# A change to a kernel

A Trainium2 kernel in raw Bass for eight cores. Each change is traced through the code before it is run; then its result is given, and at the end why.

## The inputs

From the reference program:

~~~python
D_MODEL = 1024
BATCH = 8
SEQ = 4096
DEPTH = 1
CHUNK = 64
N_LEFT_CHUNKS = 8
BAND = (N_LEFT_CHUNKS + 1) * CHUNK
D_MIX = D_MODEL
D_ATTN = D_MIX // 2
HEAD_DIM = 64
N_HEADS = D_ATTN // HEAD_DIM
D_POOL = D_MIX - D_ATTN
POOL_WINDOWS = (2, 4, 8, 16)
N_POOL_GROUPS = len(POOL_WINDOWS)
POOL_GROUP_DIM = D_POOL // N_POOL_GROUPS
REL_CLIP = 128
N_REL = 2 * REL_CLIP + 1
D_FF = 2816
D_IN = 3 * D_ATTN + D_POOL
EPS = 1e-6
NEG_INF = -1e30
def setup_inputs(seed: int = 0) -> dict:
    key = jax.random.key(seed)
    ks = jax.random.split(key, 20)
    f32 = jnp.float32
    L = DEPTH
    def nrm(k, shape, fan_in):
        return jax.random.normal(k, shape, f32) * fan_in ** -0.5
    def gain(k, shape):
        return 1.0 + 0.1 * jax.random.normal(k, shape, f32)
    return {
        "x": jax.random.normal(ks[0], (BATCH, SEQ, D_MODEL), f32),
        "ffn1_norm": gain(ks[1], (L, D_MODEL)),
        "ffn1_w_gate": nrm(ks[2], (L, D_MODEL, D_FF), D_MODEL),
        "ffn1_w_up": nrm(ks[3], (L, D_MODEL, D_FF), D_MODEL),
        "ffn1_w_down": nrm(ks[4], (L, D_FF, D_MODEL), D_FF),
        "mix_norm": gain(ks[5], (L, D_MODEL)),
        "w_in": nrm(ks[6], (L, D_MODEL, D_IN), D_MODEL),
        "q_norm": gain(ks[7], (L, HEAD_DIM)),
        "k_norm": gain(ks[8], (L, HEAD_DIM)),
        "rel_bias": 0.5 * jax.random.normal(ks[9], (L, N_HEADS, N_REL), f32),
        "pool_w": nrm(ks[10], (L, N_POOL_GROUPS, POOL_GROUP_DIM, POOL_GROUP_DIM), POOL_GROUP_DIM),
        "pool_scale": gain(ks[11], (L, D_POOL)),
        "w_out": nrm(ks[12], (L, D_MIX, D_MODEL), D_MIX),
        "ffn2_norm": gain(ks[13], (L, D_MODEL)),
        "ffn2_w_gate": nrm(ks[14], (L, D_MODEL, D_FF), D_MODEL),
        "ffn2_w_up": nrm(ks[15], (L, D_MODEL, D_FF), D_MODEL),
        "ffn2_w_down": nrm(ks[16], (L, D_FF, D_MODEL), D_FF),
        "final_norm": gain(ks[17], (L, D_MODEL)),
    }
~~~

## The kernel

This version passes the check below. Parts that the changes do not touch are left out, as marked.

~~~python
import numpy as np
from contextlib import ExitStack
import concourse.bass as bass
import concourse.mybir as mybir
from concourse.bass_utils import run_bass_kernel_spmd
F32 = mybir.dt.float32
BF16 = mybir.dt.bfloat16
ALU = mybir.AluOpType
AF = mybir.ActivationFunctionType
AX = mybir.AxisListType
D = 1024
DFF = 2816
NFC = DFF // 128
NDC = D // 128
T = 512
NR = 5
EPS = 1e-6
POOL_W = (2, 4, 8, 16)
G1, GM, G2, GF, QG, KG, PSC = 0, 8, 16, 24, 32, 33, 34
GCOL = {"N1": G1, "NM": GM, "N2": G2, "NF": GF}
MASKED = -30000.0
N_REL = 257
COLS = {"g1": 4096, "d1": 2816, "in": 4096, "out": 4096, "g2": 4096, "d2": 2816}
HELD = 6
def stages(NT):
    out = [dict(kind="NX", norm=("N1", 0))]
    out.append(dict(kind="GU", f=1, t=0, fin=[], sq=[(("N1", 1), 10)]))
    out.append(dict(kind="D", f=1, t=0, norm=("N1", 1)))
    out.append(dict(kind="GU", f=1, t=1, fin=[(("NM", 0), 2)], sq=[]))
    out.append(dict(kind="P", t=0, norm=None))
    out.append(dict(kind="DA", f=1, t=1, a=0, norm=None, hold=True))
    out.append(dict(kind="W", t=0))
    out.append(dict(kind="DT", f=1, t=1, norm=("N2", 0)))
    for i in range(1, NT):
        more = i + 1 < NT
        fin, sq = [(("NM", i), 2)], [(("N1", i + 1), 10)] if more else []
        if i == 1:
            fin, sq = [(("NM", 1), 9)], [(("NM", 1), 0), (("N1", 2), 13)]
        out.append(dict(kind="GU", f=2, t=i - 1, fin=fin, sq=sq))
        out.append(dict(kind="P", t=i, norm=("N1", i + 1) if more else None))
        out.append(dict(kind="DA", f=2, t=i - 1, a=i, norm=("N1", i + 1) if more else None, hold=not more))
        if more:
            out.append(dict(kind="GU", f=1, t=i + 1, fin=[(("NF", i - 1), 2)], sq=[]))
            out.append(dict(kind="W", t=i))
            out.append(dict(kind="D", f=1, t=i + 1, norm=("N2", i)))
        else:
            out.append(dict(kind="W", t=i))
            out.append(dict(kind="DT", f=2, t=i - 1, norm=("N2", i)))
            out.append(dict(kind="GU", f=2, t=i, fin=[(("NF", i - 1), 9)], sq=[(("NF", i - 1), 0)]))
            out.append(dict(kind="D", f=2, t=i, norm=None))
    out.append(dict(kind="NX", norm=("NF", NT - 1)))
    return out
def build_program(S):
    NT = S // T
    nc = bass.Bass("TRN2", target_bir_lowering=False, dynamic_dma_scratch_size=8192)
    dt = nc.dram_tensor
    x_h = dt("x", [NT, 128, NDC * T], F32, kind="ExternalInput").ap()
    w_h = {
        "g1": dt("wgu1", [11, 128, 4096], F32, kind="ExternalInput").ap(),
# ... lines 60 to 65 left out
    poolw_h = dt("poolw", [128, 512], F32, kind="ExternalInput").ap()
    prm_h = dt("prm", [128, 48], F32, kind="ExternalInput").ap()
    cb_h = dt("cb", [128, 128], F32, kind="ExternalInput").ap()
    invc_h = dt("invc", [128, 64], F32, kind="ExternalInput").ap()
    bias_h = dt("biasT", [128, 8 * 320], F32, kind="ExternalInput").ap()
    rows_h = dt("rows", [128, 136 + 8 * N_REL], F32, kind="ExternalInput").ap()
    y_h = dt("y", [NT, 128, NDC * T], F32, kind="ExternalOutput").ap()
    plan = stages(NT)
    norm_no, h_slot, h_reader = {}, {}, {}
    gu_no, d_no = {}, {}
    units, first_unit = [], {}
    n_gu = n_d = 0
    for s_, st_ in enumerate(plan):
# ... lines 79 to 102 left out
        if k == "W":
            units += [("out", u) for u in range(2)]
            norm_no[("N2", st_["t"])] = len(norm_no)
    h_before, last = {}, {}
    for nm in sorted((n for n in norm_no if n[0] != "NF"), key=norm_no.get):
        h_slot[nm] = len(h_slot) % 2
        h_before[nm] = last.get(h_slot[nm])
        last[h_slot[nm]] = nm
    landed = {n: 16 * (n // NR + 1) for n in range(len(units))}
    def a_units(i):
        return 16 if i == 0 else 20
    def a_base(i):
        return 0 if i == 0 else 16 + 20 * (i - 1)
    def a_unit(i, n):
        per = a_units(i) // 4
        return n // per, (4, 0, 1, 2, 3)[n % per]
    def pair_end(i, n):
        return n % (a_units(i) // 4) == a_units(i) // 4 - 1
    def d_groups(i):
        if i == 0:
            return [19 if n % 4 == 0 else 4 for n in range(16)] + [8]
        if i == NT - 1:
            return [15 if n % 5 == 0 else 4 for n in range(20)] + [8]
        return [20 if n % 5 == 0 else 5 for n in range(20)] + [16]
    def chunks_done(i, n):
        g = d_groups(i)
        return range(sum(g[:n]) // NFC, sum(g[:n + 1]) // NFC)
    with ExitStack() as es:
        E = es.enter_context
        sb = lambda name, shape, dtype: E(nc.sbuf_tensor(name, shape, dtype))
        wr = sb("wr", [128, NR, 4096], BF16)
        xt = sb("xt", [128, 3, NDC, T], F32)
        hT = sb("hT", [128, 2, NDC, T], BF16)
        hid = sb("hid", [128, NFC, T], BF16)
        kT = sb("kT", [128, 4, 2 * T], BF16)
        V = sb("V", [128, 8, 4, 3, 64], BF16)
        qn = sb("qn", [128, 4, T], BF16)
        tab = sb("tab", [128, 8, 320], F32)
        PT = sb("PT", [128, 4, 2, T], BF16)
        ub = sb("ub", [128, 2, 16 + T], F32)
        tails = sb("tails", [128, 4, 16], F32)
        ptmp = sb("ptmp", [128, 2, 16 + T], F32)
        ptmp2 = sb("ptmp2", [128, 16], F32)
        apT = sb("apT", [128, 8, T], BF16)
        sg = sb("sg", [128, 2, T], F32)
        nsq = sb("nsq", [128, 2, T], F32)
        nacc = sb("nacc", [128, 2, T], F32)
        rstd = sb("rstd", [128, 2, T], F32)
        sq = sb("sq", [128, 2, T], BF16)
        rr = sb("rr", [128, 2, T], F32)
        prm = sb("prm_s", [128, 48], F32)
        epsc = sb("epsc", [128, 2], F32)
        onesf = sb("onesf", [128, 128], F32)
        bdiag = sb("bdiag", [128, 128], BF16)
        poolw = sb("poolw_s", [128, 4, 128], BF16)
        invc = sb("invc_s", [128, 4, 16], F32)
        gd = sb("gd", [128, 8], F32)
        ps = E(nc.psum_tensor("ps", [128, 4096], F32))
        rows = xt[:, 2].rearrange("p c t -> p (c t)")[:, 0:136 + 8 * N_REL]
        sem = lambda name: E(nc.semaphore(name))
        s_prm, s_c, s_c16 = sem("prm"), sem("const"), sem("const16")
        s_w0 = sem("w0_first")
        s_w = [sem(f"w{s}") for s in range(NR)]
        s_x0 = [sem(f"x0_{c}") for c in range(4)]
        s_x = [sem(f"x{b}") for b in range(3)]
        s_y = [sem(f"y{b}") for b in range(3)]
        p_gate, p_up, p_down = sem("p_gate"), sem("p_up"), sem("p_down")
        p_u, p_qk, p_ones, p_v, p_pool = sem("p_u"), sem("p_qk"), sem("p_ones"), sem("p_v"), sem("p_pool")
        p_s, p_pv, p_out, p_sum = sem("p_s"), sem("p_pv"), sem("p_out"), sem("p_sum")
        a_silu, a_u, a_sq, a_ln, a_rr = sem("a_silu"), sem("a_u"), sem("a_sq"), sem("a_ln"), sem("a_rr")
        a_v, a_pool, a_exp, a_dln, a_den = sem("a_v"), sem("a_pool"), sem("a_exp"), sem("a_dln"), sem("a_den")
        a_nsq, a_nln, a_rstd = sem("a_nsq"), sem("a_nln"), sem("a_rstd")
        v_set, v_guard = sem("v_set"), sem("v_guard")
        g_set = sem("g_set")
        v_hid, v_res, v_mres = sem("v_hid"), sem("v_res"), sem("v_mres")
        v_add, v_h = sem("v_add"), sem("v_h")
        v_tree, v_dT, v_qk, v_bias, v_o = sem("v_tree"), sem("v_dT"), sem("v_qk"), sem("v_bias"), sem("v_o")
        block = E(nc.Block())
        bank = lambda b: ps[:, b * 512:(b + 1) * 512]
        SETUP = 4
        TREE = (2, 3, 4, 5)
        def wslot(n, cols):
            return wr[:, n % NR, 0:cols]
        def w_sem(n):
            return s_w[n % NR]
        def freed(n):
            s_ = max(s for s in first_unit if first_unit[s] <= n and plan[s]["kind"] not in ("NX",))
            st_, k = plan[s_], n - first_unit[s_]
            if st_["kind"] == "GU":
                return p_up, 22 * gu_no[s_] + 2 * k + 2
            if st_["kind"] in ("D", "DA"):
                return p_down, 8 * d_no[s_] + k + 1
            if st_["kind"] == "DT":
                return p_down, 8 * d_no[s_] + HELD + k + 1
            if st_["kind"] == "P":
                return ((p_u, 4 * st_["t"] + 4), (p_qk, 8 * st_["t"] + 4), (p_qk, 8 * st_["t"] + 8),
                        (p_v, 4 * st_["t"] + 4))[k]
            return p_out, 8 * st_["t"] + 4 * k + 4
        def h_done(nm):
            kind, k = h_reader[nm]
            return (p_up, 22 * k + 22) if kind == "GU" else (p_v, 4 * k + 4)
        def tensor_program(e):
            def token_sums(nm):
                q = norm_no[nm]
                e.wait_ge(v_add, 7 * q + 7)
                if q >= 1:
                    e.wait_ge(a_nln, q)
                e.matmul(bank(7), lhsT=onesf[:], rhs=nacc[:, q % 2, :], start=True, stop=True).then_inc(p_sum, 1)
            def gate_up(s_, st_):
                g, n0 = gu_no[s_], first_unit[s_]
                nm = ("N1" if st_["f"] == 1 else "N2", st_["t"])
                h, q = hT[:, h_slot[nm]], norm_no[nm]
                before = plan[s_ - 1]["kind"]
                if before not in ("NX", "DT"):
                    e.wait_ge(v_h, 8 * q + 8)
                prev_d = [d for s, d in d_no.items() if s < s_]
                prev_a = [p["a"] for p in plan[:s_] if p["kind"] == "DA"]
                j0 = 0
                if before == "NX":
                    w = wslot(n0, 4096).rearrange("p (m c f) -> p m c f", m=2, c=NDC)
                    e.wait_ge(s_w0, 16)
                    for c in range(NDC):
                        if c == NDC // 2:
                            e.wait_ge(w_sem(n0), landed[n0])
                        e.wait_ge(v_h, 8 * q + c + 1)
                        for j in range(2):
                            ins = e.matmul(bank(j), lhsT=w[:, 0, c, j * 128:j * 128 + 128], rhs=h[:, c, :], start=(c == 0),
                                           stop=(c == NDC - 1))
                            if c == NDC - 1:
                                ins.then_inc(p_gate, 1)
                            ins = e.matmul(bank(2 + j), lhsT=w[:, 1, c, j * 128:j * 128 + 128], rhs=h[:, c, :],
                                           start=(c == 0), stop=(c == NDC - 1))
                            if c == NDC - 1:
                                ins.then_inc(p_up, 1)
                    j0 = 2
                for j in range(j0, NFC):
                    n = n0 + j // 2
                    w = wslot(n, 4096).rearrange("p (m c f) -> p m c f", m=2, c=NDC)
                    lo = (j % 2) * 128
                    if j >= 2:
                        e.wait_ge(a_silu, 22 * g + j - 1)
                    elif prev_d:
                        e.wait_ge(v_res, 8 * max(prev_d) + 7 + j)
                    if j % 2 == 0:
                        e.wait_ge(w_sem(n), landed[n])
                    for c in range(NDC):
                        if j == 0 and before == "DT":
                            e.wait_ge(v_h, 8 * q + c + 1)
                        ins = e.matmul(bank(j % 2), lhsT=w[:, 0, c, lo:lo + 128], rhs=h[:, c, :], start=(c == 0),
                                       stop=(c == NDC - 1))
                    ins.then_inc(p_gate, 1)
                    if j >= 2:
                        e.wait_ge(v_hid, 22 * g + j - 1)
                    elif prev_a:
                        e.wait_ge(v_o, 8 * max(prev_a) + 7 + j)
                    for c in range(NDC):
                        ins = e.matmul(bank(2 + j % 2), lhsT=w[:, 1, c, lo:lo + 128], rhs=h[:, c, :], start=(c == 0),
                                       stop=(c == NDC - 1))
                    ins.then_inc(p_up, 1)
                    for fin, j1 in st_["fin"]:
                        if j == j1:
                            token_sums(fin)
# ... lines 265 to 280 left out
            def down(s_, st_):
                for m in range(8 * NFC):
                    down_mm(s_, m)
                    if m == NFC + 10 and st_["norm"] is not None:
                        token_sums(st_["norm"])
            def down_held(s_, st_):
                for m in range(HELD * NFC, 8 * NFC):
                    down_mm(s_, m)
                    if m == HELD * NFC + 14:
                        token_sums(st_["norm"])
            def projections(s_, st_):
                i, n0 = st_["t"], first_unit[s_]
                nm = ("NM", i)
                if i == 0:
                    e.wait_ge(s_c16, 32)
                    e.wait_ge(g_set, 1)
                h = hT[:, h_slot[nm]]
                e.wait_ge(v_h, 8 * norm_no[nm] + 8)
                g = max(gu_no[s] for s in gu_no if s < s_)
                for fu in range(4):
# ... lines 301 to 316 left out
                def head_sums(r):
                    if r >= 2:
                        e.wait_ge(a_ln, 8 * i + r - 1)
                    elif r == 1 and st_["norm"] is not None:
                        e.wait_ge(a_nln, norm_no[st_["norm"]] + 1)
                    e.wait_ge(a_sq, 8 * i + r + 1)
                    e.matmul(bank(6 + r % 2), lhsT=bdiag[:], rhs=sq[:, r % 2, :], start=True, stop=True).then_inc(p_ones, 1)
                for fq in range(8):
                    n = n0 + 1 + fq // 4
# ... lines 326 to 339 left out
                for ts in range(4):
# ... lines 341 to 355 left out
                    e.matmul(bank(6 + ts % 2), lhsT=poolw[:, ts, :], rhs=apT[:, 4 + ts, :], start=True,
                             stop=True).then_inc(p_pool, 1)
            def score_blocks(i, b):
                own, prev = i % 2, (i + 1) % 2
                if b == 4:
                    return [(own, 0, 0, 512)]
                if b == 3:
                    return [(prev, 3, 0, 512)]
                out = [(own, b + 1, (b + 1) * 128, 512)]
                return out if i == 0 else [(prev, b, 0, (b + 1) * 128)] + out
# ... lines 366 to 382 left out
            def weighted(i, n):
# ... lines 384 to 386 left out
                for half in range(2):
                    if b == 4 and hp > 0:
                        e.wait_ge(v_o, 8 * i + 2 * hp - 1 + half)
                    for m, (par, r, lo, hi) in enumerate(blocks):
                        v = V[:, 4 * par + r, hp].rearrange("p k d -> p (k d)")
                        ins = e.matmul(bank(2 + half)[:, lo:hi], lhsT=v[:, half * 64:half * 64 + 128],
                                       rhs=PT[:, n % 4, half, lo:hi], start=(b == 4),
                                       stop=(pair_end(i, n) and m == len(blocks) - 1), skip_group_check=True)
                ins.then_inc(p_pv, 1)
            def down_attention(s_, st_):
# ... lines 397 to 399 left out
                for n, size in enumerate(d_groups(i)):
                    for k in range(size):
                        if n == 0 and k == 6:
                            scores(i, 0)
                            scores(i, 1)
# ... lines 405 to 410 left out
            def out_projection(s_, st_):
                i, n0 = st_["t"], first_unit[s_]
                e.wait_ge(v_o, 8 * i + 6)
                e.wait_ge(a_pool, 4 * i + 4)
                def out_mm(dc, fc, first, last):
                    w = wslot(n0 + dc // 4, 4096).rearrange("p (k c f) -> p k c f", k=4, c=8)
                    ins = e.matmul(bank(4 + dc % 3), lhsT=w[:, dc % 4, fc, :], rhs=apT[:, fc, :], start=first, stop=last)
                    if last:
                        ins.then_inc(p_out, 1)
                e.wait_ge(w_sem(n0), landed[n0])
                for dc in range(2):
                    for fc in (4, 5, 6, 7, 0, 1, 2):
                        out_mm(dc, fc, fc == 4, False)
                e.wait_ge(v_o, 8 * i + 8)
                for dc in range(2):
                    out_mm(dc, 3, False, True)
                for dc in range(2, NDC):
                    if dc == 4:
                        e.wait_ge(w_sem(n0 + 1), landed[n0 + 1])
                    if dc >= 3:
                        e.wait_ge(v_mres, 8 * i + dc - 2)
                    for fc in range(8):
                        out_mm(dc, fc, fc == 0, fc == 7)
            e.wait_ge(v_set, 2)
            for s_, st_ in enumerate(plan):
                if st_["kind"] == "NX":
                    token_sums(st_["norm"])
                elif st_["kind"] == "GU":
                    gate_up(s_, st_)
                elif st_["kind"] == "D":
                    down(s_, st_)
                elif st_["kind"] == "DT":
                    down_held(s_, st_)
                elif st_["kind"] == "P":
                    projections(s_, st_)
                elif st_["kind"] == "DA":
                    down_attention(s_, st_)
                else:
                    out_projection(s_, st_)
        def scalar_program(e):
            def square(nm, c):
                q, t = norm_no[nm], nm[1]
                if c == 0:
                    if q >= 2:
                        e.wait_ge(p_sum, q - 1)
                    dst = nacc[:, q % 2, :]
                else:
                    m = 7 * q + c - 1
                    if m >= 2:
                        e.wait_ge(v_add, m - 1)
                    dst = nsq[:, m % 2, :]
                e.activation(out=dst, in_=xt[:, t % 3, c, :], func=AF.Square).then_inc(a_nsq, 1)
            def root(nm):
                q = norm_no[nm]
                e.wait_ge(p_sum, q + 1)
                if q >= 2:
                    e.wait_ge(v_h, 8 * (q - 1))
                e.activation(out=rstd[:, q % 2, :], in_=bank(7), func=AF.Ln, scale=1.0 / D,
                             bias=epsc[:, 0:1]).then_inc(a_nln, 1)
                e.wait_ge(a_nln, q + 1)
                e.activation(out=rstd[:, q % 2, :], in_=rstd[:, q % 2, :], func=AF.Exp, scale=-0.5).then_inc(a_rstd, 1)
            def gate_up(s_, st_):
                g = gu_no[s_]
                for j in range(NFC):
                    e.wait_ge(p_gate, 22 * g + j + 1)
                    if 22 * g + j >= 2:
                        e.wait_ge(v_hid, 22 * g + j - 1)
                    e.activation(out=sg[:, j % 2, :], in_=bank(j % 2), func=AF.Silu).then_inc(a_silu, 1)
                    for nm, j1 in st_["fin"]:
                        if j == j1 + 2:
                            root(nm)
                    for nm, j1 in st_["sq"]:
                        if j == j1 and nm[0] == "N1":
                            e.wait_ge(s_x[nm[1] % 3], 16 * (nm[1] // 3 + (nm[1] % 3 != 0)))
                        if j1 <= j < j1 + NDC:
                            square(nm, j - j1)
            def down_held(s_, st_):
                root(st_["norm"])
            def square_chunk(s_, st_, dc):
                e.wait_ge(v_res, 8 * d_no[s_] + dc + 1)
                square(("NM" if st_["f"] == 1 else "NF", st_["t"]), dc)
            def down(s_, st_):
                if st_["f"] == 2:
                    e.activation(out=epsc[:, 1:2], in_=epsc[:, 0:1], func=AF.Ln)
                for dc in range(NDC):
                    square_chunk(s_, st_, dc)
                    if dc == 0 and st_["norm"] is not None:
                        root(st_["norm"])
            def projections(s_, st_):
                i = st_["t"]
                for fu in range(4):
                    e.wait_ge(p_u, 4 * i + fu + 1)
                    if 4 * i + fu >= 2:
                        e.wait_ge(v_dT, 4 * i + fu - 1)
                    e.activation(out=ub[:, fu % 2, 16:16 + T], in_=bank(4 + fu % 2), func=AF.Copy).then_inc(a_u, 1)
                    if fu == 0 and st_["norm"] is not None:
                        root(st_["norm"])
                for fq in range(9):
                    if fq < 8:
                        e.wait_ge(p_qk, 8 * i + fq + 1)
                        if 8 * i + fq >= 2:
                            e.wait_ge(p_ones, 8 * i + fq - 1)
                        e.activation(out=sq[:, fq % 2, :], in_=bank(fq % 4), func=AF.Square).then_inc(a_sq, 1)
                    if fq >= 1:
                        r = fq - 1
                        n = 8 * i + r
                        e.wait_ge(p_ones, n + 1)
                        if r >= 2:
                            e.wait_ge(v_qk, n - 1)
                        elif i > 0:
                            e.wait_ge(v_o, 8 * i)
                        e.activation(out=rr[:, r % 2, :], in_=bank(6 + r % 2), func=AF.Ln, scale=1.0 / 64,
                                     bias=epsc[:, 0:1]).then_inc(a_ln, 1)
                        e.wait_ge(a_ln, n + 1)
                        e.activation(out=rr[:, r % 2, :], in_=rr[:, r % 2, :], func=AF.Exp, scale=-0.5).then_inc(a_rr, 1)
                for ts in range(4):
                    e.wait_ge(p_v, 4 * i + ts + 1)
                    e.activation(out=V[:, 4 * (i % 2) + ts, :, 0:3:2, :],
                                 in_=bank(4 + ts % 2).rearrange("p (a e d) -> p a e d", a=4, e=2),
                                 func=AF.Copy).then_inc(a_v, 1)
                    e.wait_ge(p_pool, 4 * i + ts + 1)
                    e.activation(out=apT[:, 4 + ts, :], in_=bank(6 + ts % 2), func=AF.Copy,
                                 scale=prm[:, PSC + ts:PSC + ts + 1]).then_inc(a_pool, 1)
            def exp_scores(i, n):
                hp, b = a_unit(i, n)
                k = a_base(i) + n
                e.wait_ge(v_bias, k + 1)
                if k >= 4:
                    e.wait_ge(p_pv, k - 3)
                lo = (b + 1) * 128 if i == 0 and b < 3 else 0
                pair = ps[:, (4 + 2 * (n % 2)) * 512:(6 + 2 * (n % 2)) * 512].rearrange("p (e t) -> p e t", e=2)
                e.activation(out=PT[:, n % 4, :, lo:T], in_=pair[:, :, lo:T], func=AF.Exp, scale=0.125,
                             bias=gd[:, 7:8]).then_inc(a_exp, 1)
            def denominators(i, hp):
                e.wait_ge(p_pv, a_base(i) + (hp + 1) * (a_units(i) // 4))
                k = 4 * i + hp
                if hp >= 2:
                    e.wait_ge(v_o, 8 * i + 2 * (hp - 1))
                else:
                    e.wait_ge(v_qk, 8 * i + 8)
                e.activation(out=rr[0:64, hp % 2, :], in_=bank(2)[64:128, :], func=AF.Ln).then_inc(a_dln, 1)
                e.activation(out=rr[64:128, hp % 2, :], in_=bank(3)[0:64, :], func=AF.Ln).then_inc(a_dln, 1)
                e.wait_ge(a_dln, 2 * k + 2)
                e.activation(out=rr[:, hp % 2, :], in_=rr[:, hp % 2, :], func=AF.Exp, scale=-1.0).then_inc(a_den, 1)
            def down_attention(s_, st_):
                i = st_["a"]
                exp_scores(i, 0)
                exp_scores(i, 1)
                for n in range(a_units(i) + 1):
                    for dc in chunks_done(i, n):
                        if not st_["hold"]:
                            square_chunk(s_, st_, dc)
                    if n < a_units(i) and pair_end(i, n):
                        denominators(i, a_unit(i, n)[0])
                    if n + 2 < a_units(i):
                        exp_scores(i, n + 2)
            def out_projection(s_, st_):
                i = st_["t"]
                for dc in range(NDC):
                    e.wait_ge(v_mres, 8 * i + dc + 1)
                    square(("N2", i), dc)
            e.wait_ge(v_set, 1)
            for s_, st_ in enumerate(plan):
                if st_["kind"] == "NX":
                    if s_ == 0:
                        for c in range(NDC):
                            if c % 2 == 0:
                                e.wait_ge(s_x0[c // 2], 16)
                            square(("N1", 0), c)
                    root(st_["norm"])
                elif st_["kind"] == "GU":
                    gate_up(s_, st_)
                elif st_["kind"] == "D":
                    down(s_, st_)
                elif st_["kind"] == "DT":
                    down_held(s_, st_)
                elif st_["kind"] == "P":
                    if st_["t"] == 0:
                        e.wait_ge(s_prm, 16)
                        e.wait_ge(v_guard, 9)
                    projections(s_, st_)
                elif st_["kind"] == "DA":
                    down_attention(s_, st_)
                else:
                    out_projection(s_, st_)
        def vector_program(e):
            def add_square(nm, c):
                if c == 0:
                    return
                q = norm_no[nm]
                m = 7 * q + c - 1
                e.wait_ge(a_nsq, 8 * q + c + 1)
                if c >= 2:
                    e.wait_ge(v_add, m)
                e.tensor_tensor(out=nacc[:, q % 2, :], in0=nacc[:, q % 2, :], in1=nsq[:, m % 2, :],
                                op=ALU.add).then_inc(v_add, 1)
            def normed(nm, c):
                q, t = norm_no[nm], nm[1]
                col = GCOL[nm[0]] + c
                if c == 0:
                    e.wait_ge(a_rstd, q + 1)
                    if nm[0] != "NF" and h_before[nm] is not None:
                        done, val = h_done(h_before[nm])
                        e.wait_ge(done, val)
                src = xt[:, t % 3, c, :]
                dst = src if nm[0] == "NF" else hT[:, h_slot[nm], c, :]
                e.scalar_tensor_tensor(out=dst, in0=src, scalar=prm[:, col:col + 1], in1=rstd[:, q % 2, :], op0=ALU.mult,
                                       op1=ALU.mult).then_inc(v_h, 1)
            def gate_up(s_, st_):
                g = gu_no[s_]
                prev_d = [d for s, d in d_no.items() if s < s_]
                for j in range(NFC):
                    e.wait_ge(p_up, 22 * g + j + 1)
                    e.wait_ge(a_silu, 22 * g + j + 1)
                    if j == 0 and prev_d:
                        e.wait_ge(p_down, 8 * max(prev_d) + 8)
                    e.tensor_tensor(out=hid[:, j, :], in0=sg[:, j % 2, :], in1=bank(2 + j % 2), op=ALU.mult).then_inc(v_hid, 1)
                    for nm, j1 in st_["fin"]:
                        if j1 + 3 <= j < j1 + 7:
                            normed(nm, 2 * (j - j1 - 3))
                            normed(nm, 2 * (j - j1 - 3) + 1)
                    for nm, j1 in st_["sq"]:
                        if j1 <= j < j1 + NDC:
                            add_square(nm, j - j1)
                    if s_ == 3 and j >= 18:
                        table_part(j - 18)
            def table_part(k):
                c3 = rows[:, 128:136]
                rel = rows[:, 136:136 + 8 * N_REL].rearrange("p (h r) -> p h r", h=8)
                if k == 0:
                    e.wait_ge(s_c, 48)
                    e.wait_ge(v_set, SETUP)
                    for h in range(8):
                        ins = e.tensor_scalar(out=tab[:, h, :], in0=tab[:, h, :], scalar1=c3[:, h:h + 1], scalar2=8.0,
                                              op0=ALU.subtract, op1=ALU.mult)
                    ins.then_inc(v_guard, 1)
                elif k == 1:
                    e.tensor_tensor(out=rel, in0=rel, in1=c3.unsqueeze(2).broadcast_to([128, 8, N_REL]),
                                    op=ALU.subtract).then_inc(v_guard, 1)
                    e.tensor_tensor(out=rows[:, 0:64], in0=rows[:, 0:64], in1=rows[:, 64:128],
                                    op=ALU.mult).then_inc(v_guard, 1)
                elif k == 2:
                    e.wait_ge(v_guard, 3)
# ... lines 654 to 656 left out
                else:
                    e.wait_ge(v_guard, 4)
                    e.tensor_scalar(out=gd[:, 3:4], in0=gd[:, 2:3], scalar1=-1.0, scalar2=None,
                                    op0=ALU.mult).then_inc(v_guard, 1)
                    e.wait_ge(v_guard, 5)
                    e.tensor_tensor(out=gd[:, 4:5], in0=gd[:, 1:2], in1=gd[:, 3:4], op=ALU.max).then_inc(v_guard, 1)
# ... lines 663 to 671 left out
            def down_held(s_, st_):
                for c in range(NDC):
                    normed(st_["norm"], c)
                    if c == 3:
                        residual(s_, st_, HELD)
                residual(s_, st_, HELD + 1)
            def residual(s_, st_, dc):
                e.wait_ge(p_down, 8 * d_no[s_] + dc + 1)
                xs = xt[:, st_["t"] % 3, dc, :]
                e.scalar_tensor_tensor(out=xs, in0=bank(dc % 2), scalar=0.5, in1=xs, op0=ALU.mult,
                                       op1=ALU.add).then_inc(v_res, 1)
            def down(s_, st_):
                nm = ("NM" if st_["f"] == 1 else "NF", st_["t"])
                for dc in range(NDC):
                    residual(s_, st_, dc)
                    if st_["norm"] is not None and 2 <= dc < 6:
                        normed(st_["norm"], 2 * (dc - 2))
                        normed(st_["norm"], 2 * (dc - 2) + 1)
                    add_square(nm, dc)
            def window_means(i, g):
                W_ = 16 + T
                A, B = ptmp[:, 0, :], ptmp[:, 1, :]
                U = ub[:, g % 2, :]
# ... lines 695 to 719 left out
                if i == 0:
                    e.tensor_tensor(out=ptmp2[:], in0=Sx[:, 16:32], in1=invc[:, g, :], op=ALU.mult).then_inc(v_tree, 1)
                    e.wait_ge(v_tree, t0 + 1)
                    e.tensor_tensor(out=dst[:, 0:16], in0=ptmp2[:], in1=U[:, 16:32], op=ALU.subtract).then_inc(v_tree, 1)
                    t0 += 2
                lo = 16 if i == 0 else 0
                e.scalar_tensor_tensor(out=dst[:, lo:T], in0=Sx[:, 16 + lo:W_], scalar=1.0 / POOL_W[g],
                                       in1=U[:, 16 + lo:W_], op0=ALU.mult, op1=ALU.subtract).then_inc(v_tree, 1)
                e.wait_ge(v_tree, t0 + 1)
                e.engine_nop().then_inc(v_dT, 1)
            def projections(s_, st_):
                i = st_["t"]
                for g in range(3):
                    window_means(i, g)
                for fq in range(8):
                    if fq == 4:
                        window_means(i, 3)
                    e.wait_ge(a_rr, 8 * i + fq + 1)
                    pb = bank(fq % 4)
                    dst = qn[:, fq, :] if fq < 4 else kT[:, fq - 4, (i % 2) * T:(i % 2) * T + T]
                    gain = prm[:, QG:QG + 1] if fq < 4 else prm[:, KG:KG + 1]
                    e.scalar_tensor_tensor(out=dst, in0=pb, scalar=gain, in1=rr[:, fq % 2, :], op0=ALU.mult,
                                           op1=ALU.mult).then_inc(v_qk, 1)
            def bias(i, n):
                hp, b = a_unit(i, n)
# ... lines 745 to 758 left out
            def heads_scaled(i, hp):
                e.wait_ge(a_den, 4 * i + hp + 1)
                e.tensor_tensor(out=apT[0:64, hp, :], in0=bank(2)[0:64, :], in1=rr[0:64, hp % 2, :],
                                op=ALU.mult).then_inc(v_o, 1)
                e.tensor_tensor(out=apT[64:128, hp, :], in0=bank(3)[64:128, :], in1=rr[64:128, hp % 2, :],
                                op=ALU.mult).then_inc(v_o, 1)
            def down_attention(s_, st_):
                i = st_["a"]
                nm = ("NM" if st_["f"] == 1 else "NF", st_["t"])
                bias(i, 0)
                bias(i, 1)
                late = []
                for n in range(a_units(i) + 1):
                    done = list(chunks_done(i, n))
                    for dc in done:
                        residual(s_, st_, dc)
                    if n > 0 and pair_end(i, n - 1):
                        heads_scaled(i, a_unit(i, n - 1)[0])
                    if n + 2 < a_units(i):
                        bias(i, n + 2)
                    for dc in late:
                        add_square(nm, dc)
                    late = [] if st_["hold"] else done
                    if st_["norm"] is not None and 2 <= n < 10:
                        normed(st_["norm"], n - 2)
                for dc in late:
                    add_square(nm, dc)
            def out_projection(s_, st_):
                i = st_["t"]
                for dc in range(NDC):
                    e.wait_ge(p_out, 8 * i + dc + 1)
                    xs = xt[:, i % 3, dc, :]
                    e.tensor_tensor(out=xs, in0=bank(4 + dc % 3), in1=xs, op=ALU.add).then_inc(v_mres, 1)
                    if dc > 0:
                        add_square(("N2", i), dc - 1)
                add_square(("N2", i), NDC - 1)
            e.memset(epsc[:], EPS).then_inc(v_set, 1)
            e.memset(onesf[:], 1.0).then_inc(v_set, 1)
            e.memset(tails[:], 0.0).then_inc(v_set, 1)
            e.memset(gd[:], 0.0).then_inc(v_set, 1)
            e.wait_ge(s_prm, 16)
            for s_, st_ in enumerate(plan):
                if st_["kind"] == "NX":
                    if s_ == 0:
                        for c in range(1, NDC):
                            add_square(("N1", 0), c)
                    for c in range(NDC):
                        normed(st_["norm"], c)
                elif st_["kind"] == "GU":
                    gate_up(s_, st_)
                elif st_["kind"] == "D":
                    down(s_, st_)
                elif st_["kind"] == "DT":
                    down_held(s_, st_)
                elif st_["kind"] == "P":
                    projections(s_, st_)
                elif st_["kind"] == "DA":
                    down_attention(s_, st_)
                else:
                    out_projection(s_, st_)
        def gpsimd_program(e):
            for half, x_part, landing in ((0, 1, s_w0), (1, 3, s_w[0])):
                e.wait_ge(s_x0[x_part], 16)
                c0 = half * NDC // 2
                e.dma_start(out=wslot(0, 4096).rearrange("p (m c f) -> p m c f", m=2, c=NDC)[:, :, c0:c0 + NDC // 2],
                            in_=w_h["g1"][0].rearrange("p (m c f) -> p m c f", m=2, c=NDC)[:, :, c0:c0 + NDC // 2]
                            ).then_inc(landing, 16)
            for n, (kind, k) in enumerate(units):
                if n == 0:
                    continue
                if n >= NR:
                    done, val = freed(n - NR)
                    e.wait_ge(done, val)
                e.dma_start(out=wslot(n, COLS[kind]), in_=w_h[kind][k]).then_inc(s_w[n % NR], 16)
                if n == NR:
                    e.memset(V[:, :, :, 1, :], 1.0).then_inc(g_set, 1)
                    e.dma_start(out=bdiag[:], in_=cb_h[:, :]).then_inc(s_c16, 16)
                    e.dma_start(out=poolw[:].rearrange("p g d -> p (g d)"), in_=poolw_h[:, :]).then_inc(s_c16, 16)
        def sync_program(e):
            def load_x(t):
                if t >= 3:
                    e.wait_ge(s_y[t % 3], 16 * (t // 3))
                e.dma_start(out=xt[:, t % 3], in_=x_h[t].rearrange("p (c t) -> p c t", c=NDC)).then_inc(s_x[t % 3], 16)
            def store_y(t):
                e.wait_ge(v_h, 8 * norm_no[("NF", t)] + 8)
                e.dma_start(out=y_h[t].rearrange("p (c t) -> p c t", c=NDC), in_=xt[:, t % 3]).then_inc(s_y[t % 3], 16)
            e.dma_start(out=prm[:], in_=prm_h[:, :]).then_inc(s_prm, 16)
            for c in range(4):
                e.dma_start(out=xt[:, 0, 2 * c:2 * c + 2, :],
                            in_=x_h[0].rearrange("p (c t) -> p c t", c=NDC)[:, 2 * c:2 * c + 2, :]).then_inc(s_x0[c], 16)
            e.wait_ge(p_up, 2)
            load_x(1)
            for s_, st_ in enumerate(plan):
                if st_["kind"] == "GU" and st_["f"] == 1 and st_["t"] == 1:
                    e.wait_ge(p_up, 24)
                    e.dma_start(out=rows, in_=rows_h[:, :]).then_inc(s_c, 16)
                    e.dma_start(out=tab[:].rearrange("p h q -> p (h q)"), in_=bias_h[:, :]).then_inc(s_c, 16)
                    e.dma_start(out=invc[:].rearrange("p g t -> p (g t)"), in_=invc_h[:, :]).then_inc(s_c, 16)
                if st_["kind"] == "GU" and st_["f"] == 2 and st_["t"] == 0:
                    e.wait_ge(v_guard, 4)
                    e.wait_ge(p_out, 1)
                    load_x(2)
                if st_["kind"] == "W" and 0 < st_["t"] < NT - 1:
                    store_y(st_["t"] - 1)
                if st_["kind"] == "D" and st_["f"] == 1 and 2 <= st_["t"] < NT - 1:
                    e.wait_ge(p_down, 8 * d_no[s_] + 1)
                    load_x(st_["t"] + 1)
                if st_["kind"] == "D" and st_["t"] == NT - 1 and st_["f"] == 2:
                    store_y(NT - 2)
            t = NT - 1
            for c in range(0, NDC, 2):
                e.wait_ge(v_h, 8 * norm_no[("NF", t)] + c + 2)
                e.dma_start(out=y_h[t].rearrange("p (c t) -> p c t", c=NDC)[:, c:c + 2, :],
                            in_=xt[:, t % 3, c:c + 2, :]).then_inc(s_y[t % 3], 16)
            for b in range(3):
                e.wait_ge(s_y[b], 16 * ((NT - b + 2) // 3 + (3 if b == (NT - 1) % 3 else 0)))
        @block.sync
        def _(e):
            sync_program(e)
        @block.gpsimd
        def _(e):
            gpsimd_program(e)
        @block.scalar
        def _(e):
            scalar_program(e)
        @block.vector
        def _(e):
            vector_program(e)
        @block.tensor
        def _(e):
            tensor_program(e)
    return nc
def host_consts(q_norm, k_norm, rel_bias, pool_w, pool_scale, ffn1_norm, mix_norm, ffn2_norm, final_norm):
    f32 = np.float32
    prm = np.zeros((128, 48), f32)
    for col, g in ((G1, ffn1_norm), (GM, mix_norm), (G2, ffn2_norm), (GF, final_norm)):
        prm[:, col:col + 8] = np.asarray(g, f32).reshape(8, 128).T
    prm[:, QG] = np.tile(np.asarray(q_norm, f32), 2)
    prm[:, KG] = np.tile(np.asarray(k_norm, f32), 2)
    prm[:, PSC:PSC + 4] = np.asarray(pool_scale, f32).reshape(4, 128).T
    blk = np.arange(128) // 64
    cb = (blk[:, None] == blk[None, :]).astype(f32)
# ... lines 901 to 915 left out
    pw = np.ascontiguousarray(np.asarray(pool_w, f32).transpose(1, 0, 2)).reshape(128, 512)
    return dict(prm=prm, cb=cb, invc=invc.reshape(128, 64), biasT=biasT, rows=rows, poolw=pw)
def gate_up_units(wg, wu):
    w = np.stack([np.asarray(wg, np.float32), np.asarray(wu, np.float32)])
    w = w.reshape(2, 8, 128, 11, 256).transpose(3, 2, 0, 1, 4)
    return np.ascontiguousarray(w).reshape(11, 128, 4096)
def down_units(wd):
    w = np.asarray(wd, np.float32).reshape(22, 128, 8, 128).transpose(2, 1, 0, 3)
    return np.ascontiguousarray(w).reshape(8, 128, 2816)
def in_units(w):
    w = np.asarray(w, np.float32)
    out = []
    for lo in (1536, 0, 512):
        out.append(w[:, lo:lo + 512].reshape(8, 128, 4, 128).transpose(1, 2, 0, 3).reshape(128, 4096))
    out.append(w[:, 1024:1536].reshape(8, 128, 512).transpose(1, 0, 2).reshape(128, 4096))
    return np.ascontiguousarray(np.stack(out))
def out_units(w):
    w = np.asarray(w, np.float32).reshape(8, 128, 2, 4, 128).transpose(2, 1, 3, 0, 4)
    return np.ascontiguousarray(w).reshape(2, 128, 4096)
_NC_CACHE = {}
def make_in_maps(inputs, S):
# ... lines 937 to 945 left out
    NT = S // T
# ... lines 947 to 949 left out
        maps.append(dict(x=np.ascontiguousarray(xb).reshape(NT, 128, 4096), **shared))
    return maps
def kernel(**inputs):
    inputs = {k: np.asarray(v) for k, v in inputs.items()}
    B, S, _ = inputs["x"].shape
# ... lines 955 to 965 left out
~~~

## The check

Each version is built for the chip and then run in the instruction-level simulator with its race detector on. The run must end, and the outputs must be finite and agree with the reference within bounds. A version can fail by a data race, a semaphore race, a deadlock, NaN or inf, wrong values, a read of memory that it has not written, or a refusal by the build. The simulator fills memory that was never written with NaN and refuses most reads of bytes that still belong to an earlier tile. The race detector takes semaphore waits and drains, with what follows from them, as order. Queue order serves between TensorE's matmuls and transposes, except in the row-tile case below; on another engine it does not order a compute instruction's write after an earlier compute instruction's read, whatever the distance. It also counts as data races, when nothing orders them, two engines on one PSUM bank and 32-partition quadrant, reads included; two matmuls from different row tiles of one tiling mode into one bank and quadrant; and two Pool instructions in which different Q7 cores both read or both write the same 16 partitions, the cores being counted from each operand's start partition. A wait on an engine's compute instruction covers its earlier compute instructions. Most reads of SBUF or PSUM bytes last written under another tensor's name are refused, padding included.

## Change 1, to the kernel above

~~~diff
--- before.py
+++ after.py
@@ -22,9 +22,10 @@
 N_REL = 257
 COLS = {"g1": 4096, "d1": 2816, "in": 4096, "out": 4096, "g2": 4096, "d2": 2816}
 HELD = 6
+WARM = 26
 def stages(NT):
     out = [dict(kind="NX", norm=("N1", 0))]
-    out.append(dict(kind="GU", f=1, t=0, fin=[], sq=[(("N1", 1), 10)]))
+    out.append(dict(kind="GU", f=1, t=0, fin=[], sq=[(("N1", 1), 14)]))
     out.append(dict(kind="D", f=1, t=0, norm=("N1", 1)))
     out.append(dict(kind="GU", f=1, t=1, fin=[(("NM", 0), 2)], sq=[]))
     out.append(dict(kind="P", t=0, norm=None))
@@ -153,6 +154,7 @@
         prm = sb("prm_s", [128, 48], F32)
         epsc = sb("epsc", [128, 2], F32)
         onesf = sb("onesf", [128, 128], F32)
+        warm = sb("warm", [128, T], BF16)
         bdiag = sb("bdiag", [128, 128], BF16)
         poolw = sb("poolw_s", [128, 4, 128], BF16)
         invc = sb("invc_s", [128, 4, 16], F32)
@@ -173,13 +175,13 @@
         a_v, a_pool, a_exp, a_dln, a_den = sem("a_v"), sem("a_pool"), sem("a_exp"), sem("a_dln"), sem("a_den")
         a_nsq, a_nln, a_rstd = sem("a_nsq"), sem("a_nln"), sem("a_rstd")
         v_set, v_guard = sem("v_set"), sem("v_guard")
-        g_set = sem("g_set")
+        g_set, g_y = sem("g_set"), sem("g_y")
         v_hid, v_res, v_mres = sem("v_hid"), sem("v_res"), sem("v_mres")
         v_add, v_h = sem("v_add"), sem("v_h")
         v_tree, v_dT, v_qk, v_bias, v_o = sem("v_tree"), sem("v_dT"), sem("v_qk"), sem("v_bias"), sem("v_o")
         block = E(nc.Block())
         bank = lambda b: ps[:, b * 512:(b + 1) * 512]
-        SETUP = 4
+        SETUP = 5
         TREE = (2, 3, 4, 5)
         def wslot(n, cols):
             return wr[:, n % NR, 0:cols]
@@ -431,7 +433,10 @@
                         e.wait_ge(v_mres, 8 * i + dc - 2)
                     for fc in range(8):
                         out_mm(dc, fc, fc == 0, fc == 7)
-            e.wait_ge(v_set, 2)
+            e.wait_ge(v_set, 3)
+            e.wait_ge(s_x0[0], 16)
+            for _ in range(WARM):
+                e.matmul(bank(0), lhsT=warm[:, 0:128], rhs=warm[:], start=True, stop=True)
             for s_, st_ in enumerate(plan):
                 if st_["kind"] == "NX":
                     token_sums(st_["norm"])
@@ -578,6 +583,8 @@
                                 e.wait_ge(s_x0[c // 2], 16)
                             square(("N1", 0), c)
                     root(st_["norm"])
+                    if s_ == 0:
+                        e.activation(out=epsc[:, 1:2], in_=epsc[:, 0:1], func=AF.Silu)
                 elif st_["kind"] == "GU":
                     gate_up(s_, st_)
                 elif st_["kind"] == "D":
@@ -794,6 +801,7 @@
                 add_square(("N2", i), NDC - 1)
             e.memset(epsc[:], EPS).then_inc(v_set, 1)
             e.memset(onesf[:], 1.0).then_inc(v_set, 1)
+            e.memset(warm[:], 1.0).then_inc(v_set, 1)
             e.memset(tails[:], 0.0).then_inc(v_set, 1)
             e.memset(gd[:], 0.0).then_inc(v_set, 1)
             e.wait_ge(s_prm, 16)
@@ -802,7 +810,7 @@
                     if s_ == 0:
                         for c in range(1, NDC):
                             add_square(("N1", 0), c)
-                    for c in range(NDC):
+                    for c in range(NDC if s_ == 0 else NDC - 3):
                         normed(st_["norm"], c)
                 elif st_["kind"] == "GU":
                     gate_up(s_, st_)
@@ -834,6 +842,12 @@
                     e.memset(V[:, :, :, 1, :], 1.0).then_inc(g_set, 1)
                     e.dma_start(out=bdiag[:], in_=cb_h[:, :]).then_inc(s_c16, 16)
                     e.dma_start(out=poolw[:].rearrange("p g d -> p (g d)"), in_=poolw_h[:, :]).then_inc(s_c16, 16)
+            t, q = NT - 1, norm_no[("NF", NT - 1)]
+            e.wait_ge(a_rstd, q + 1)
+            for c in range(NDC - 3, NDC):
+                xs = xt[:, t % 3, c, :]
+                e.scalar_tensor_tensor(out=xs, in0=xs, scalar=prm[:, GF + c:GF + c + 1], in1=rstd[:, q % 2, :],
+                                       op0=ALU.mult, op1=ALU.mult).then_inc(g_y, 1)
         def sync_program(e):
             def load_x(t):
                 if t >= 3:
@@ -846,7 +860,7 @@
             for c in range(4):
                 e.dma_start(out=xt[:, 0, 2 * c:2 * c + 2, :],
                             in_=x_h[0].rearrange("p (c t) -> p c t", c=NDC)[:, 2 * c:2 * c + 2, :]).then_inc(s_x0[c], 16)
-            e.wait_ge(p_up, 2)
+            e.wait_ge(p_up, 8)
             load_x(1)
             for s_, st_ in enumerate(plan):
                 if st_["kind"] == "GU" and st_["f"] == 1 and st_["t"] == 1:
@@ -866,12 +880,13 @@
                 if st_["kind"] == "D" and st_["t"] == NT - 1 and st_["f"] == 2:
                     store_y(NT - 2)
             t = NT - 1
-            for c in range(0, NDC, 2):
-                e.wait_ge(v_h, 8 * norm_no[("NF", t)] + c + 2)
-                e.dma_start(out=y_h[t].rearrange("p (c t) -> p c t", c=NDC)[:, c:c + 2, :],
-                            in_=xt[:, t % 3, c:c + 2, :]).then_inc(s_y[t % 3], 16)
+            for c, z, done, val in ((0, 2, v_h, 2), (5, 6, g_y, 1), (2, 4, v_h, 4), (6, 7, g_y, 2), (4, 5, v_h, 5),
+                                    (7, 8, g_y, 3)):
+                e.wait_ge(done, val + (8 * norm_no[("NF", t)] if c < 5 else 0))
+                e.dma_start(out=y_h[t].rearrange("p (c t) -> p c t", c=NDC)[:, c:z, :],
+                            in_=xt[:, t % 3, c:z, :]).then_inc(s_y[t % 3], 16)
             for b in range(3):
-                e.wait_ge(s_y[b], 16 * ((NT - b + 2) // 3 + (3 if b == (NT - 1) % 3 else 0)))
+                e.wait_ge(s_y[b], 16 * ((NT - b + 2) // 3 + (5 if b == (NT - 1) % 3 else 0)))
         @block.sync
         def _(e):
             sync_program(e)
~~~

### Trace

1. Hunks in order:
 - `WARM = 26`; the first GU's `sq` entry for ("N1", 1) starts at 14, not 10 (buffers `nsq`, `nacc`; semaphores `a_nsq`, `v_add`).
 - New SBUF tensor `warm`, [128, 512] BF16.
 - New semaphore `g_y`; `SETUP` goes from 4 to 5.
 - TensorE waits `v_set` 3 and `s_x0[0]` 16, then runs 26 matmuls into bank 0.
 - ScalarE gains a Silu of `epsc[:, 0:1]` into `epsc[:, 1:2]` in the first NX stage.
 - VectorE gains a memset of `warm` as third setup write; the last NX stage normalises 5 chunks, not 8.
 - GpSimd ends with three `scalar_tensor_tensor` on `xt` chunks 5 to 7, each adding 1 to `g_y`.
 - Sync loads x(1) after `p_up` 8, not 2. The last tile leaves in six stores, and the closing `s_y` count takes 5 in place of 3.

2. The moved squares. `if j1 <= j < j1 + NDC` with j1 = 14 gives j = 14..21, and NFC = 22, so all eight chunks still fit. At j = 14 ScalarE waits `s_x[1]` for 16 and squares c = 0 into `nacc[:, 1]` (q = 1, no `p_sum` wait). At j = 15, c = 1, m = 7, it waits `v_add` 6, which the first norm's seven adds give. At j = 18, c = 4, m = 10, it waits `v_add` 9, given by VectorE's add for c = 2 at j = 16. At j = 21, c = 7, m = 13, it waits `v_add` 12, from the add at c = 5, j = 19. VectorE's last add waits `a_nsq` 16, which that same trip supplies. No circle arises.

3. Does the next stage need these sums too soon? In D, `token_sums` comes at m = 32 and waits `v_add` 14, reached by VectorE at the end of GU, before `residual(0)`. ScalarE first squares ("NM", 0) chunk 0 into `nacc[:, 0]` behind `p_sum` 1, then `root(("N1", 1))` waits `p_sum` 2. VectorE's first `normed` of that norm is at dc = 2. TensorE at m = 32 depends on nothing that `root` holds back, so the chain runs through.

4. The later load of x(1). `e.wait_ge(p_up, 8)` is met when TensorE ends j = 7 (two counts from the NX loop, then one per j). ScalarE first stops for x(1) at j = 14. Up to j = 7 TensorE needs only `v_h` of the first norm, `a_silu`, `v_hid` and weights, and the GpSimd weight queue does not wait on x(1). The following sync wait is `p_up` 24, higher than 8. No hang.

5. Setup counts. The order is now `epsc` 1, `onesf` 2, `warm` 3, `tails` 4, `gd` 5. ScalarE's `wait_ge(v_set, 1)` still covers `epsc`; TensorE's 3 covers `onesf` and `warm`. `table_part(0)` waits `v_set` SETUP = 5, in stage 3, before the first P stage, so it covers `tails` and `gd` for later VectorE work. ScalarE reads `gd[:, 7:8]` only after `v_guard` 9, whose increments follow that wait. Parts of `table_part` and `window_means` are left out, yet they run after the printed SETUP wait.

6. The warm matmuls. Both operands are `warm`, bf16, with 128 stationary columns and a 512-column moving operand; the output is 512 fp32, exactly bank 0. Each has `start=True, stop=True`. The first real use is `e.matmul(bank(j), ... start=(c == 0)`, which starts anew, so no residue is added. Can ScalarE collide with them in bank 0? Its first access is Silu behind `p_gate` 1, a later TensorE instruction, and a wait covers earlier ones. Writes from one engine with one full tile rest on queue order; the Trainium skill (PSUM) says matmuls start and complete in program order. `s_x0[0]` has one DMA increment of 16 from sync, which waits for nothing beforehand. No hang here.

7. The Silu on `epsc`. Input and initial value come from the memset behind `v_set` 1. The other ScalarE writer of column 1 is the Ln in `down` for `f == 2`, which occurs only in the last D stage. Is that second write ordered after the first without queue order? Yes: later Silus increment `a_silu`, VectorE waits it and increments `v_hid`, and ScalarE waits `v_hid`, all before the Ln. Column 0 is never rewritten. The value is finite.

8. Space in bytes per partition. `wr` 40960, `xt` 49152, `hT` 16384, `hid` 22528: 129024. `kT` 8192, `V` 12288, `qn` 4096, `tab` 10240, `PT` 8192: 172032. `ub` 4224, `tails` 256, `ptmp` 4224, `ptmp2` 64, `apT` 8192: 188992. `sg`, `nsq`, `nacc`, `rstd` 16384, `sq` 2048, `rr` 4096: 211520. The small ones (192, 8, 512, 256, 1024, 256, 32) make 213800, and `warm` 1024 makes 214824. With 8192 bytes of scratch out of 229376 the limit is about 221,000, so about 6,200 bytes remain.

9. The GpSimd tail: operands. `xs`, `prm` and `rstd` are all SBUF fp32 on 128 partitions; no PSUM. Every operand starts at partition 0, so each Q7 core keeps to its own 16 partitions, and in-place work is elementwise. The three instructions write different chunks. The Trainium skill does not say whether this exact op has a GpSimd form; nothing printed forbids it, so a small risk of refusal stays.

10. The GpSimd tail: order. `e.wait_ge(a_rstd, q + 1)` follows the final Exp. Before it ScalarE squared every chunk of this tile, each behind `v_res`, so VectorE's residual writes and ScalarE's reads of chunks 5 to 7 are both covered. `rstd[:, q % 2]` is complete and not rewritten. `prm` arrived by DMA; ScalarE waited `s_prm` 16 before the first P, which passes along. VectorE touches only chunks 0..4 in `range(NDC if s_ == 0 else NDC - 3)`. Shared reads of `rstd` and `prm` are harmless. GpSimd reaches this point after all weight DMAs, whose `freed` waits precede the final norm, so it blocks nobody.

11. Counts on `v_h` and `g_y`. The last norm gives 8q + 1 to 8q + 5. The stores wait 8q + 2 for chunks 0..1, 8q + 4 for 2..3 and 8q + 5 for 4; `g_y` 1, 2, 3 stand for chunks 5, 6, 7. The tuple's `c < 5` picks the offset rightly. No one waits for 8q + 8 of the last norm: `store_y` is called up to NT - 2, and `root` looks only at earlier norms.

12. Store totals. With NT = 8, t = 7 lies in slot 1. Slot 1 has stores for t = 1 and 4, then six pieces: 8. The closing wait is 16 * ((8 - 1 + 2) // 3 + 5) = 16 * 8. Slot 0 expects 3, slot 2 expects 2, unchanged. Intermediate waits on slot 1 come earlier, in `load_x`: 32 for t = 7, when only two stores have been issued. The mixed completions serve only the full total, so no semaphore race follows.

13. The counts agree, and each new access has a completion wait behind it. The riskiest is GpSimd's in-place write to `xt` chunks 5 to 7, closed by `e.wait_ge(a_rstd, q + 1)`, with `g_y` before each store. A clean pass is expected; the leftover doubt is a builder rule for the GpSimd op.

Verdict before the run: it passes the check (chance of passing: 91 in 100).

### Result

The version was refused by the build.

~~~text
ValueError: I-812: Engine Pool is invalid for TensorScalarPtr instruction. Must be DVE. A scalar_tensor_tensor runs only on the Vector engine (DVE), and the compiler refuses the program. Use nc.vector.scalar_tensor_tensor
  line 971, in kernel: _NC_CACHE[S] = build_program(S)
  line 893, in build_program: @block.gpsimd
  line 895, in _: gpsimd_program(e)
  line 849, in gpsimd_program: e.scalar_tensor_tensor(out=xs, in0=xs, scalar=prm[:, GF + c:GF + c + 1], in1=rstd[:, q % 2, :],
~~~

## Trying a fix

The build refuses the instruction of line 849: "Engine Pool is invalid for TensorScalarPtr instruction. Must be DVE". That is the `e.scalar_tensor_tensor` which change 1 put at the end of `gpsimd_program`, on chunks 5 to 7 of the last tile. Step 9 left this open as a small risk. Every other `scalar_tensor_tensor` printed is in `vector_program`, so no second place needs mending.

A repair can give GpSimd both multiplications in a form it runs, with the tail kept there. Two `tensor_tensor` products do it: by `rstd`, then by the `prm` column broadcast along the row. The second reads what the first wrote, so it needs a wait on `g_y`. Each chunk then adds 2, and the stores must wait for 2, 4 and 6 in place of 1, 2 and 3.

~~~diff
--- before.py
+++ after.py
@@ -847,6 +847,8 @@
             for c in range(NDC - 3, NDC):
                 xs = xt[:, t % 3, c, :]
-                e.scalar_tensor_tensor(out=xs, in0=xs, scalar=prm[:, GF + c:GF + c + 1], in1=rstd[:, q % 2, :],
-                                       op0=ALU.mult, op1=ALU.mult).then_inc(g_y, 1)
+                e.tensor_tensor(out=xs, in0=xs, in1=rstd[:, q % 2, :], op=ALU.mult).then_inc(g_y, 1)
+                e.wait_ge(g_y, 2 * (c - (NDC - 3)) + 1)
+                e.tensor_tensor(out=xs, in0=xs, in1=prm[:, GF + c:GF + c + 1].broadcast_to([128, T]),
+                                op=ALU.mult).then_inc(g_y, 1)
         def sync_program(e):
             def load_x(t):
@@ -881,6 +883,6 @@
                     store_y(NT - 2)
             t = NT - 1
-            for c, z, done, val in ((0, 2, v_h, 2), (5, 6, g_y, 1), (2, 4, v_h, 4), (6, 7, g_y, 2), (4, 5, v_h, 5),
-                                    (7, 8, g_y, 3)):
+            for c, z, done, val in ((0, 2, v_h, 2), (5, 6, g_y, 2), (2, 4, v_h, 4), (6, 7, g_y, 4), (4, 5, v_h, 5),
+                                    (7, 8, g_y, 6)):
                 e.wait_ge(done, val + (8 * norm_no[("NF", t)] if c < 5 else 0))
                 e.dma_start(out=y_h[t].rearrange("p (c t) -> p c t", c=NDC)[:, c:z, :],
~~~

In the tail GpSimd now issues only two-tensor products on SBUF fp32 operands that start at partition 0. Inside a chunk the waits are 1, 3 and 5, each met by the product just before it; the stores wait for 2, 4 and 6, the finished chunks. The `s_y` totals and the space stay as they were. What remains open is whether the builder takes the broadcast of one `prm` column, and any fault that the refusal hid. Both look unlikely. Chance of passing: 88 in 100.

The patched version passed the check.

The run confirms that the build takes both Pool products, the broadcast `prm` column included, and that the check passes with the stores at 2, 4 and 6; the patched version was not run on a chip. The patch cures the fault. The wait inside each chunk gives the order that the check asks for, since the second product reads the first one's result; no version without it was run. It gives up the fused form: six Pool instructions replace three. The printed lines show no other place to mend.

## Why change 1 failed

The deciding rule is the message's: a `scalar_tensor_tensor` belongs to the Vector engine alone, whatever its operands, and no wait or count bears on that. The Trainium skill's GPSIMD page describes a `tensor_tensor` on GpSimd, and the run bears that form out. Before the change these chunks were normalised by `normed`, inside `vector_program`, where the fused call is legal.

On a chip. The build refuses this version, so no program exists and nothing reaches a chip.

The trace in hindsight. Step 9 is where the trace went wrong. It noted that "nothing printed forbids it" and left "a small risk of refusal". The absence of a ban was taken as near permission. Before the change, GpSimd's only compute instruction was `e.memset(V[:, :, :, 1, :], 1.0)`. The same GPSIMD page describes `tensor_tensor`, `tensor_copy`, `memset` and `iota` for the engine, so a fused op with a pointer scalar deserved a far higher risk, though the outright ban comes from the message.

Step 12 took NT as 8; that follows only if the run uses the full `SEQ` of 4096, and the formula holds for it. The patched version doubles the counts on `g_y` and leaves the totals on `s_y` alone.

To carry over. When a change moves or adds a compute instruction on GpSimd, check that this exact op is one the engine takes. By the message, `scalar_tensor_tensor` is Vector only, while a plain `tensor_tensor` was accepted.
